# A change to a kernel

A Trainium2 kernel in Tile. Each change is traced through the code before it is run; then its result is given, and at the end why.

## The inputs

From the reference program:

~~~python
D_MODEL = 4096
BATCH = 1
SEQ = 256
DEPTH = 2
N_MEM = 256
REC_WIDTH = 3 * D_MODEL // 4
XA_HEADS = 4
XA_HEAD_DIM = D_MODEL // (4 * XA_HEADS)
XA_WIDTH = XA_HEADS * XA_HEAD_DIM
IN_WIDTH = 2 * REC_WIDTH + 2 * XA_WIDTH
MIX_WIDTH = REC_WIDTH + XA_WIDTH
S5_GROUP = 16
S5_GROUPS = REC_WIDTH // S5_GROUP
S5_STATE = 64
S5_DT_MIN = 1e-3
S5_DT_MAX = 1e-1
LRU_BLOCK = 256
LRU_BLOCKS = REC_WIDTH // LRU_BLOCK
LRU_C = 8.0
CONV_W = 4
N_MIXERS = 2
N_A = (DEPTH + 1) // 2
N_B = DEPTH // 2
EPS = 1e-6
kernel_name = 'hybrid_s5_rglru_memxattn_sandwich'
~~~

The reference program's inputs, by name, type and shape:

~~~text
x: float32 [1, 256, 4096]
mem: float32 [1, 256, 4096]
w_in: float32 [2, 4096, 8192]
w_kv: float32 [2, 4096, 2048]
w_out: float32 [2, 4096, 4096]
pre_norm: float32 [2, 4096]
post_norm: float32 [2, 4096]
mem_norm: float32 [2, 4096]
s5_lam_re: float32 [1, 192, 64]
s5_lam_im: float32 [1, 192, 64]
s5_log_step: float32 [1, 192]
s5_b_re: float32 [1, 192, 64, 16]
s5_b_im: float32 [1, 192, 64, 16]
s5_c_re: float32 [1, 192, 16, 64]
s5_c_im: float32 [1, 192, 16, 64]
s5_d: float32 [1, 3072]
s5_w_glu: float32 [1, 3072, 3072]
s5_b_glu: float32 [1, 3072]
lru_conv_w: float32 [1, 4, 3072]
lru_conv_b: float32 [1, 3072]
lru_w_a: float32 [1, 12, 256, 256]
lru_b_a: float32 [1, 12, 256]
lru_w_x: float32 [1, 12, 256, 256]
lru_b_x: float32 [1, 12, 256]
lru_lam: float32 [1, 3072]
~~~

## The kernel

This version passes the check below. Parts that the changes do not touch are left out, as marked.

~~~python
from collections import deque
from contextlib import ExitStack
import numpy as np
import concourse.bass as bass
import concourse.tile as tile
from concourse import mybir
from concourse._compat import with_exitstack
from concourse.masks import make_identity
F32 = mybir.dt.float32
F32R = mybir.dt.float32r
I32 = mybir.dt.int32
AF = mybir.ActivationFunctionType
ALU = mybir.AluOpType
PSUM = bass.MemoryType.PSUM
DRAM = bass.MemoryType.DRAM
D = 4096
T = 256
E = 3072
XA = 1024
EPS = 1e-6
KD = D // 128
KE = E // 128
KX = XA // 128
NT = 96
BT = 48
TH = T // 2
MAGIC = 12582912.0
SM = {}
_o = 0
for _n, _w in (("pre", 2 * KD), ("post", 2 * KD), ("memg", 2 * KD), ("d", KE), ("bglu", KE),
               ("cw", 4 * KE), ("cb", KE), ("ba", KE), ("bx", KE), ("lam", KE)):
    SM[_n] = (_o, _w)
    _o += _w
SM_W = _o
def size(ap):
    n = 1
    for s in ap.shape[1:]:
        n *= s
    return n
class Trunk:
    def __init__(self, ctx, tc, I, out):
        self.tc, self.nc, self.I, self.out = tc, tc.nc, I, out
# ... lines 43 to 47 left out
        self.step = -6
        self.side = deque()
        self.steps = []
# ... lines 51 to 54 left out
    def _dve(self, c, n=512):
        self.dve_t += c
        if n <= 128 and self.pen:
            if self.pieces:
                self.fill()
            else:
                self.dve_t += self.pen
    def tt(self, out, a, b, op):
        self._dve(1.04 * size(out) + 70, size(out))
        self.nc.vector.tensor_tensor(out=out, in0=a, in1=b, op=op)
    def add(self, out, a, b):
        self.tt(out, a, b, ALU.add)
    def sub(self, out, a, b):
        self.tt(out, a, b, ALU.subtract)
    def mul(self, out, a, b):
        self.tt(out, a, b, ALU.mult)
    def stt(self, out, a, s, b, op0, op1):
        self._dve(1.04 * size(out) + 130, size(out))
        self.nc.vector.scalar_tensor_tensor(out=out, in0=a, scalar=s, in1=b, op0=op0, op1=op1)
    def ts(self, out, a, s1, op0, s2=None, op1=None):
        self._dve(0.55 * size(out) + 70, size(out))
        if op1 is None:
            self.nc.vector.tensor_scalar(out=out, in0=a, scalar1=s1, scalar2=None, op0=op0)
        else:
            self.nc.vector.tensor_scalar(out=out, in0=a, scalar1=s1, scalar2=s2, op0=op0, op1=op1)
    def vcopy(self, out, a):
        self._dve(0.7 * size(out) + 70)
        self.nc.vector.tensor_copy(out=out, in_=a)
    def recip(self, out, a):
        self._dve(7 * size(out) + 70)
        self.nc.vector.reciprocal(out=out, in_=a)
    def act(self, out, a, f=AF.Identity, **kw):
        self.act_t += 0.86 * size(out) + 110
        self.nc.scalar.activation(out=out, in_=a, func=f, **kw)
    def acopy(self, out, a):
        self.act_t += 0.86 * size(out) + 110
        self.nc.scalar.copy(out=out, in_=a)
    def mm(self, out, lhsT, rhs, start, stop, cost):
        self.pe_t += cost
        self.nc.tensor.matmul(out, lhsT=lhsT, rhs=rhs, start=start, stop=stop)
    def dma(self, out, in_):
        out, in_ = (a.bitcast(F32) if a.dtype == F32R else a for a in (out, in_))
        self.nc.sync.dma_start(out=out, in_=in_)
    def fill(self):
        if self.pieces:
            self.pieces.popleft()()
    def at(self, k, fn):
        self.due.setdefault(max(k, self.step + self.late), deque()).append(fn)
    def hook(self, i, fn):
        self.hooks.setdefault(i, []).append(fn)
    def setup(self):
        tc, ctx = self.tc, self.ctx
        P = lambda name, bufs, **kw: ctx.enter_context(tc.tile_pool(name=name, bufs=bufs, **kw))
        self.cpool = P("const", 1)
        self.wraw = P("wraw", 3)
        self.whi = P("whi", 6)
        self.wlo = P("wlo", 6)
        self.big = P("big", 1)
        self.ev = P("ev", 3)
        self.stp = P("st", 2)
        self.ps_acc = P("psacc", 4, space=PSUM)
        self.ps_x = P("psx", 3, space=PSUM)
        self.ps_m = P("psm", 1, space=PSUM)
        self.pm = self.ps_m.tile([128, 2, T], F32, name="pm")
        self.dram = P("dram", 1, space=DRAM)
        dt = lambda n, s, d=F32: self.dram.tile(s, d, name=n, tag=n)
# ... lines 121 to 125 left out
        self.sil = dt("sil", [KE, 128, T])
# ... lines 127 to 129 left out
        self.qd = [dt(f"qd{i}", [KX, 128, T]) for i in range(2)]
        self.sq = [dt(f"sqd{i}", [KX, 128, T]) for i in range(2)]
        self.kd = [dt(f"kd{i}", [KX, 128, T]) for i in range(2)]
        self.vd = [dt(f"vd{i}", [2, 128, XA]) for i in range(2)]
        c = self.cpool
        self.sm = c.tile([128, SM_W], F32, name="sm")
        self.ones = c.tile([128, 128], F32, name="ones")
        self.ident = c.tile([128, 128], F32, name="ident")
        self.n4sp = c.tile([128, KE], F32, name="n4sp")
        self.acc = c.tile([128, 2, T], F32, name="acc")
        self.rbx = c.tile([128, T], F32, name="rbx")
        self.rbm = c.tile([128, T], F32, name="rbm")
        self.colm = c.tile([128, 2], F32, name="colm")
        self.nc.vector.memset(self.ones, 1.0)
        make_identity(self.nc, self.ident)
    def small(self, name, i, n=1):
        o = SM[name][0] + i
        return self.sm[:, o:o + n]
    def acc_square(self, src, first):
        sq = self.stp.tile([128, 2, T], F32, name="sq", tag="sq", bufs=1)
        self.act(sq, src, AF.Square)
        if first:
            self.vcopy(self.acc, sq)
        else:
            self.add(self.acc, self.acc, sq)
    def rstd(self, rb, col, when, then=None):
        nc = self.nc
        st = {}
        def s0():
            ps = self.pm[:, 0, :]
            st["ps"] = ps
            for n in range(2):
                for j in range(2):
                    self.mm(ps[:, n:n + 1], self.acc[:, j, n * 128:n * 128 + 128], self.ones[:, 0:1],
                            j == 0, j == 1, 100)
        def s1():
            v = self.stp.tile([128, 8], F32, name="nv", tag="nv", bufs=2)
            st["v"] = v
            self.ts(v[:, 0:2], st["ps"][:, 0:2], 1.0 / D, ALU.mult, EPS, ALU.add)
            self.act(v[:, 2:4], v[:, 0:2], AF.Sqrt)
            self.act_t += 2700
        def s2():
            v = st["v"]
            self.recip(v[:, 4:6], v[:, 2:4])
            self.mul(v[:, 6:8], v[:, 4:6], v[:, 4:6])
            self.mul(v[:, 6:8], v[:, 6:8], v[:, 0:2])
            self.ts(v[:, 6:8], v[:, 6:8], -0.5, ALU.mult, 1.5, ALU.add)
            self.mul(col, v[:, 4:6], v[:, 6:8])
            dg = self.ev.tile([128, T], F32, name="dg", tag="e1")
            st["dg"] = dg
            for n in range(2):
                self.ts(dg[:, n * 128:n * 128 + 128], self.ident, col[:, n:n + 1], ALU.mult)
        def s3():
            ps = self.pm[:, 0, :]
            st["ps2"] = ps
            for n in range(2):
                self.mm(ps[:, n * 128:n * 128 + 128], self.ones, st["dg"][:, n * 128:n * 128 + 128],
                        True, True, 220)
        def s4():
            if rb is not None:
                self.vcopy(rb, st["ps2"])
            if then is not None:
                then()
        for i, f in zip((1, 2, 3, 5, 6), (s0, s1, s2, s3, s4)):
            self.at(when + i, f)
    def prep(self, src, gain, layer, dst, ks, square=False, last=False, rb=None, col=None):
        st = self.stp.tile([128, 2, T], F32, name="st", tag="st")
        for j, k in enumerate(ks):
            self.dma(st[:, j, :], src[k])
        def go():
            for j, k in enumerate(ks):
                g = self.small(gain, layer * KD + k)
                self.act(dst[:, 0, k, :], st[:, j, :], AF.Identity, scale=g)
                self.stt(dst[:, 1, k, :], st[:, j, :], g, dst[:, 0, k, :].bitcast(F32), ALU.mult, ALU.subtract)
            if square:
                self.acc_square(st, ks[0] == 0)
                if last:
                    self.rstd(rb, col, self.step + 1)
        return go
    def prep_phase(self, start, src, gain, layer, dst, square=False, rb=None, col=None, spacing=1):
        def load(c):
            if c >= KD // 2:
                return
            f = self.prep(src, gain, layer, dst(), (2 * c, 2 * c + 1), square, c == KD // 2 - 1, rb, col)
            def go():
                f()
                load(c + 2)
            self.hook(start + int(c * spacing), go)
        self.hook(start - 3, lambda: load(0))
        self.hook(start - 2, lambda: load(1))
    def add_phase(self, w, nm, ks, operand, evac, mc=4, kc=2, vproj=False, ready=lambda kg: True, m0=0,
                  whole=False):
        nkg = len(ks) // kc
        for mg in range(nm // mc):
            grp = {}
            for kg in range(nkg):
                self.steps.append(dict(w=w, idx=mg * nkg + kg, mg=mg, kg=kg, nkg=nkg, grp=grp, mc=mc, kc=kc,
                                       ks=ks[kg * kc:kg * kc + kc], operand=operand, evac=evac, v=vproj, m0=m0, whole=whole,
                                       ready=(lambda mg=mg, kg=kg: mg > 0 or ready(kg))))
    def load_w(self, i):
        if not 0 <= i < len(self.steps):
            return
        s = self.steps[i]
        raw = self.wraw.tile([128, 1024], F32, name="raw", tag="raw")
        self.dma(raw, s["w"][s["idx"]])
        s["raw"] = raw
    def split_w(self, i):
# ... lines 237 to 239 left out
        raw = s.pop("raw")
        s["hi"], s["lo"] = [], []
        for h in range(2):
            hi = self.whi.tile([128, 512], F32R, name="hi", tag="hi")
            lo = self.wlo.tile([128, 512], F32R, name="lo", tag="lo")
# ... lines 245 to 248 left out
            for j in range(np_):
                def piece(j=j, h=h, hi=hi, lo=lo, n=512 // np_):
                    c = slice(j * n, j * n + n)
                    r = slice(h * 512 + j * n, h * 512 + j * n + n)
                    self.sub(lo[:, c], raw[:, r], hi[:, c].bitcast(F32))
                self.pieces.append(piece)
    def mm_step(self, i):
        s = self.steps[i]
        if "custom" in s:
            s["custom"](s)
            return
        hi, lo = s["hi"], s["lo"]
        X = s["operand"]()
        grp, mc, kc = s["grp"], s["mc"], s["kc"]
        if s["kg"] == 0:
            if s["v"]:
                grp["acc"] = [self.ps_acc.tile([128, 512], F32, name="acc", tag="acc") for _ in range(2)]
            else:
                grp["acc"] = [self.ps_acc.tile([128, 2, T], F32, name="acc", tag="acc") for _ in range(mc // 2)]
        end = s["kg"] == s["nkg"] - 1
        order = [(kk, range(mc)) for kk in range(kc)]
        if end and not s["v"]:
            order = [(kk, (m,)) for m in range(mc) for kk in range(kc)]
        for kk, ms in order:
            k = s["ks"][kk]
            first = s["kg"] == 0 and kk == 0
            last = end and kk == kc - 1
            xh, xl = X[:, 0, k, :], X[:, 1, k, :]
            if s["v"]:
                wh, wl = hi[kk], lo[kk]
                for n in range(2):
                    a = grp["acc"][n]
                    r = slice(n * 128, n * 128 + 128)
                    self.mm(a, xh[:, r], wh, first, False, 217)
                    self.mm(a, xl[:, r], wh, False, False, 217)
                    self.mm(a, xh[:, r], wl, False, last, 217)
            else:
                for m in ms:
                    a = grp["acc"][m // 2][:, m % 2, :]
                    h, c = (kk * mc + m) // 4, (kk * mc + m) % 4 * 128
                    wh, wl = hi[h][:, c:c + 128], lo[h][:, c:c + 128]
                    self.mm(a, wh, xh, first and m % 2 == 0, False, 109)
                    self.mm(a, wh, xl, False, False, 109)
                    self.mm(a, wl, xh, False, last and m % 2 == 1, 109)
        if s["kg"] == s["nkg"] - 1:
            acc = grp["acc"]
            if s["v"]:
                for n in range(2):
                    self.at(self.step + 1 + 2 * n, lambda n=n: s["evac"](s["m0"] + s["mg"], n, acc[n]))
            else:
                if s["whole"]:
                    self.at(self.step + 1, lambda: s["evac"](s["mg"] * mc, acc, 0))
                for m in range(0 if s["whole"] else mc):
                    self.at(self.step + 1 + (max(0, m - 1) if mc != 4 else m), lambda m=m: s["evac"](s["m0"] + s["mg"] * mc + m, acc[m // 2][:, m % 2, :]))
        del s["hi"], s["lo"]
    def run_side(self):
        while self.side and self.dve_t < self.pe_t and self.act_t < self.pe_t:
            self.late = 1
            try:
                if next(self.side[0]) == "wait":
                    return
            except StopIteration:
                self.side.popleft()
            finally:
                self.late = 0
# ... lines 314 to 341 left out
    def e(self, tag, dt=F32):
        return self.ev.tile([128, T], dt, name=tag, tag=tag)
    def ev_u0(self, m, ps):
        u = self.e("e1")
        v = lambda t: t.rearrange("p (t e) -> p e t", e=2)
        self.mul(u.rearrange("p (e t) -> p e t", e=2), v(ps), v(self.rbx))
        def c():
            self.dma(self.uF[m], u)
            self.done.add(("u", m))
        self.at(self.step + 2, c)
    def ev_silu(self, dst):
        def f(m, ps):
            g, sg, o = self.e("e1"), self.e("e2"), self.e("e3")
            self.mul(g, ps, self.rbx)
            self.act(sg, g, AF.Sigmoid)
            self.at(self.step + 1, lambda: self.mul(o, g, sg))
            self.at(self.step + 2, lambda: self.dma(dst[m], o))
        return f
    def ev_row(self, dst, rb):
        def f(m, ps):
            o = self.e("e1")
            self.mul(o, ps, rb)
            self.at(self.step + 2, lambda: self.dma(dst[m], o))
        return f
    def ev_v(self, dst, tag="sq"):
        def f(half, n, ps):
            o = self.stp.tile([128, 2, T], F32, name=tag, tag=tag, bufs=1 if tag == "sq" else 2).rearrange("p a b -> p (a b)")
            self.act(o, ps, AF.Identity, scale=self.colm[:, n:n + 1])
            self.dma(dst[n, :, half * 512:half * 512 + 512], o)
        return f
    def put_mixed(self, X, k, y):
        self.acopy(X[:, 0, k, :], y)
        self.at(self.step + 1, lambda: self.sub(X[:, 1, k, :], y, X[:, 0, k, :].bitcast(F32)))
    def ev_glu(self, m, ps):
        st = self.stp.tile([128, 2, T], F32, name="st", tag="st")
        self.dma(st[:, 0, :], self.gF[m])
        self.dma(st[:, 1, :], self.sil[m])
        sg, y = self.e("e1"), self.e("e2")
        self.act(sg, ps, AF.Sigmoid, bias=self.small("bglu", m))
        def b():
            self.mul(y, sg, st[:, 0, :])
            self.mul(y, y, st[:, 1, :])
            self.put_mixed(self.B, m, y)
        self.at(self.step + 1, b)
    def ev_out(self, layer, m, accs, i, out, last):
        ps = accs[i]
        sq = self.stp.tile([128, 2, T], F32, name="sq", tag="sq", bufs=1)
        self.act(sq, ps, AF.Square)
        for j in range(2):
            out(m + j, ps[:, j, :], self.small("post", layer * KD + m + j))
        def b():
            if m == 0:
                self.vcopy(self.acc, sq)
            else:
                self.add(self.acc, self.acc, sq)
            if i == 0:
                self.ev_out(layer, m + 2, accs, 1, out, last)
            elif m == KD - 2:
                last()
        self.at(self.step + 1, b)
    def ev_out0(self, m, accs, i):
        def out(k, ps, g):
            o = self.e(("e1", "e2")[k % 2])
            self.act(o, ps, AF.Identity, scale=g)
            self.at(self.step + 2, lambda: self.dma(self.og[k], o))
        def last():
            self.rstd(self.rbx, self.colm2, self.step, then=self.boundary)
            self.boundary_begin()
            self.boundary_load(0)
            self.boundary_load(1)
        self.ev_out(0, m, accs, i, out, last)
    def boundary_begin(self):
        self.bdctx = ExitStack()
        self.bd = self.bdctx.enter_context(self.tc.tile_pool(name="bd", bufs=3))
        self.bdl = {}
    def boundary_load(self, c):
        if c >= KD // 2:
            return
        o = self.bd.tile([128, 2, T], F32, name="bo", tag="bo", bufs=2)
        for j in range(2):
            self.dma(o[:, j, :], self.og[2 * c + j])
        self.bdl[c] = o
    def boundary(self):
        self.B = self.big.tile([128, 2, KD, T], F32R, name="Bhn", tag="B")
        rb = self.rbx.unsqueeze(1).to_broadcast([128, 2, T])
        for c in range(KD // 2):
            r = {}
            def f0(c=c, r=r):
                o = self.bdl.pop(c)
                h = self.bd.tile([128, 2, T], F32, name="bh", tag="bh", bufs=4)
                r["h"] = h
                self.mul(h, o, rb)
                self.nc.gpsimd.dma_start(out=h, in_=self.I["x"][2 * c:2 * c + 2].rearrange("k p t -> p k t"),
                                         accum_op=ALU.add)
                self.boundary_load(c + 2)
            def f1(c=c, r=r):
                for j in range(2):
                    k = 2 * c + j
                    self.act(self.B[:, 0, k, :], r["h"][:, j, :], AF.Identity, scale=self.small("pre", KD + k))
                r["sq"] = self.bd.tile([128, 2, T], F32, name="bs", tag="bs", bufs=1)
                self.act(r["sq"], r["h"], AF.Square)
# ... lines 443 to 460 left out
    def set_rb(self):
        self.rbx = self.rbx2
        self.bdctx.close()
        self.lru_begin()
    def ev_g1(self, m, ps):
        st = self.stp.tile([128, 2, T], F32, name="st", tag="st")
        self.dma(st[:, 0, :], self.hs[m])
        g, sg = self.e("e1"), self.e("e2")
        self.mul(g, ps, self.rbx)
        self.act(sg, g, AF.Sigmoid)
        def b():
            self.mul(g, g, sg)
            self.mul(g, g, st[:, 0, :])
            self.put_mixed(self.A, m, g)
        self.at(self.step + 1, b)
    def ev_out1(self, m, accs, i):
        if m == 0:
            self.fin = self.big.tile([128, 2, KD, T], F32, name="Bfin", tag="B")
        def out(k, ps, g):
            self.act(self.fin[:, 0, k, :], ps, AF.Identity, scale=g)
            self.dma(self.fin[:, 1, k, :], self.h1[k])
        self.ev_out(1, m, accs, i, out, lambda: self.rstd(None, self.colm2, self.step, then=self.final))
    def final(self):
        k0 = 0
# ... lines 485 to 496 left out
    def poly(self, p, x, cs):
        self.ts(p, x, cs[0], ALU.mult, cs[1], ALU.add)
        for i, c in enumerate(cs[2:]):
            self.mul(p, p, x)
            self.fill()
            self.ts(p, p, c, ALU.add)
            self.fill()
            if i % 2:
                yield
# ... lines 506 to 581 left out
    def s5(self):
        I, at = self.I, self.at
        es = ExitStack()
        sp = es.enter_context(self.tc.tile_pool(name="s5", bufs=2))
        X0 = self.big.tile([128, 16384], F32, name="Bs5", tag="B")
        XN = BT * 2 * (TH + 1)
        X = X0[:, 0:XN].rearrange("p (n c t) -> p n c t", n=BT, c=2)
        tail = lambda o, n: X0[:, XN + o:XN + o + n]
        cf = sp.tile([128, 6 * NT], F32, name="cf", bufs=1)
        ar, ai, kr, nki, k2r, nk2i = (cf[:, i * NT:(i + 1) * NT] for i in range(6))
        A2 = sp.tile([128, NT, 2, 2], F32, name="A2", bufs=1)
# ... lines 593 to 644 left out
        d0s = [sp.tile([128, 128], F32, name=f"d0{i}", tag=f"d0{i}", bufs=1) for i in range(2)]
        W = [sp.tile([128, 1024], F32, name=f"W{i}", tag=f"W{i}", bufs=1) for i in range(2)] + [tail(2560, 1024)]
        W = [w.rearrange("p (i j c q) -> p i j c q", i=2, j=2, c=2) for w in W]
# ... lines 648 to 651 left out
        ps = self.ps_x.tile([128, 2, T], F32, name="psa", tag="x")
# ... lines 653 to 660 left out
        for f in self.s5_a_b(X0[:, 4096:], 0, KE // 2):
            yield f() if f else "wait"
        for _ in range(3):
            yield "wait"
        self.ab = deque(self.s5_a_b(tail(0, 3072), 12, 6) + self.s5_a_b(tail(0, 3072), 18, 6))
        self.nc.gpsimd.memset(X[:, :, :, 0:1], 0.0)
        st = {}
        def x_load(ct, w, u):
            u = u.rearrange("p (i t) -> p i t", i=2)
            src = self.uF[ct].rearrange("(i j c) (e t) -> j e c i t", i=2, j=2, e=2)
            for e, b in enumerate((self.bD, I["s5b"])):
                bv = b.rearrange("(i j c) t k q -> j t c i k q", i=2, j=2)
                for j in range(2):
                    r = slice(64 * j + 32 * e, 64 * j + 32 * e + 32)
                    self.dma(w[r, :, j], bv[j, ct])
                    self.dma(u[r], src[j, e])
            st["x", ct] = (w, u, self.step)
        def x_mm(blk, ct):
            w, u, _ = st.pop(("x", ct))
            for i in range(2):
                ps = self.ps_x.tile([128, 2, 2, TH], F32, name="psx", tag="x")
                for j in range(2):
                    for c in range(2):
                        self.mm(ps[:, j, c, :], w[:, i, j, c, :], u[:, i, :], True, True, 218)
                n = 4 * ct - blk * BT + 2 * i
                self.acopy(X[:, n:n + 2, :, 1:], ps)
        v4 = lambda t: t.rearrange("p (c j m) -> p c j m", c=2, j=4)
        def y_load(ct, part):
            s = st.setdefault(ct, {})
            if part == 0:
                s["craw"] = v4(tail(1536 + 256 * (ct % 2), 256))
                self.dma(s["craw"], I["s5c"][ct])
            elif part == 1:
                s["b2"] = v4(tail(2048 + 256 * (ct % 2), 256))
                self.dma(s["b2"], I["s5b2"][ct])
            else:
                s["u"] = sp.tile([128, T], F32, name="u", tag="u")
                self.dma(s["u"], self.uF[ct])
        def y_coef(ct):
            s = st[ct]
            P = v4(tail(3584, 256))
            Q = v4(sp.tile([128, 256], F32, name="cQ", tag="cQ", bufs=1))
            g = self.nc.gpsimd
            for i, (re, im) in enumerate(((kr, nki), (k2r, nk2i))):
                C = v4(tail(2560 + 512 * (ct % 2) + 256 * i, 256))
# ... lines 706 to 711 left out
        def d0_mm(ct):
            s = st[ct]
            d = self.pm[:, 0, 0:32]
            for k in range(2):
                for j in range(4):
                    self.mm(d[32 * j:32 * j + 32], s["b2"][:, k, j, :], s["C", 0][:, k, j, :], k == 0, k == 1, 66)
        def d0_copy(ct):
            d = d0s[ct % 2]
            for j in range(4):
                r = slice(32 * j, 32 * j + 32)
                self.acopy(d[r, r], self.pm[r, 0, 0:32])
# ... lines 723 to 735 left out
        def y_tasks(blk, ct, S):
# ... lines 737 to 740 left out
            def f3():
                self.stt(y.rearrange("p (t e) -> p e t", e=2), s["u"].rearrange("p (e t) -> p e t", e=2),
                         self.small("d", ct), s["y"], ALU.mult, ALU.add)
            def f4():
                self.act(w, y, AF.Square)
                self.act(w, w, AF.Identity, scale=0.044715, bias=self.ones[:, 0:1])
            def f8():
                r["h"] = sp.tile([128, T], F32R, name="gh", tag="gh", bufs=1)
                self.acopy(r["h"], y)
            def f9():
                gl = sp.tile([128, T], F32R, name="gl", tag="gl", bufs=1)
                self.sub(gl, y, r["h"].bitcast(F32))
                self.dma(self.gF[ct], y)
                self.dma(self.gHL[0, ct], r["h"])
                self.dma(self.gHL[1, ct], gl)
                self.done.add(("g", ct))
                del st[ct]
# ... lines 758 to 771 left out
        for blk in range(NT // BT):
# ... lines 773 to 790 left out
            for t in range(1, TH):
                m = sp.tile([128, BT, 2, 2], F32, name="m", tag="m")
# ... lines 793 to 808 left out
            S = self.step + 6
# ... lines 810 to 814 left out
    def s5_a_b(self, region, t0, n):
        tt = slice(t0, t0 + n)
        A, B, P, Q = (region[:, 128 * n * i:128 * n * i + 128 * n].rearrange("p (t k q) -> p t k q", k=2, q=64)
# ... lines 818 to 823 left out
        def load():
            self.dma(B, self.I["s5bc"][:, tt])
            for j, g, r in rows:
                self.dma(A[r].rearrange("p t k q -> p t (k q)"),
                         a5[j, g, tt].unsqueeze(0).to_broadcast([16, n, 128]))
        def add(h):
            self.sub(P[:, h, 0], P[:, h, 0], Q[:, h, 1])
            self.fill()
            self.add(P[:, h, 1], P[:, h, 1], Q[:, h, 0])
        def store():
            for j, g, r in rows:
                self.dma(b5[j, g, g, :, tt], P[r])
# ... lines 836 to 838 left out
    def seqfill(self):
        if self.pieces:
            self.fill()
        else:
            self._dve(130)
    def attention(self, layer, X):
        es = ExitStack()
        ap = es.enter_context(self.tc.tile_pool(name=f"att{layer}", bufs=2))
        L = {}
        def load(h):
            if h >= 4:
                return
            q = ap.tile([128, 2, T], F32, name="q", tag="q")
            k = ap.tile([128, 2, T], F32, name="k", tag="k")
            v = ap.tile([128, 2, T], F32, name="v", tag="v")
            s = ap.tile([128, 2, T], F32, name="s", tag="s")
            for j in range(2):
                self.dma(q[:, j], self.qd[layer][2 * h + j])
                self.dma(k[:, j], self.kd[layer][2 * h + j])
                self.dma(s[:, j], self.sq[layer][2 * h + j])
                self.dma(v[:, j], self.vd[layer][j, :, h * 256:h * 256 + 256])
            L[h] = (q, k, v, s)
        load(0)
        for _ in range(3):
            yield "wait"
        for h in range(4):
            load(h + 1)
            q, k, v, s = L.pop(h)
            ps = self.ps_x.tile([128, 2, T], F32, name="pss", tag="x")
# ... lines 868 to 871 left out
            p = ap.tile([128, 2, T], F32, name="p", tag="p", bufs=1)
            sc = ap.tile([128, 8], F32, name="sc", tag="sc")
# ... lines 874 to 888 left out
            pT = ap.tile([128, 2, T], F32, name="pT", tag="pT", bufs=1)
            pst = self.ps_x.tile([128, 2, T], F32, name="pst", tag="x")
# ... lines 891 to 899 left out
            pso = self.ps_x.tile([128, 2, T], F32, name="pso", tag="x")
# ... lines 901 to 912 left out
    def lru_setup(self):
        lam = self.small("lam", 0, KE)
        lp = self.lp
        s = [lp.tile([128, KE], F32, name=f"ls{i}", tag=f"ls{i}", bufs=1) for i in range(6)]
        ki = lp.tile([128, KE], I32, name="lki", tag="lki", bufs=1)
# ... lines 918 to 935 left out
    def lru_begin(self):
        self.lpctx = ExitStack()
        self.lp = self.lpctx.enter_context(self.tc.tile_pool(name="lru", bufs=2))
        self.side.append(self.lru_setup())
    def lru_block(self, b, G):
        lp, at = self.lp, self.at
        L = self.lru[b] = {}
        cw = lambda t, m: self.small("cw", t * KE + m)
        def load():
            L["u"] = lp.tile([128, 2, T], F32, name="u", tag="u", bufs=1)
            for j in range(2):
                self.dma(L["u"][:, j], self.uF[2 * b + j])
        def c0():
            L["xc"] = lp.tile([128, 2, T], F32, name="xc", tag="xc")
            for j in range(2):
                m = 2 * b + j
                self.act(L["xc"][:, j], L["u"][:, j], AF.Identity, scale=cw(3, m), bias=self.small("cb", m))
        def c1(j):
            xc, u = L["xc"][:, j], L["u"][:, j]
            for s in (1, 2, 3):
                self.stt(xc[:, s:], u[:, :T - s], cw(3 - s, 2 * b + j), xc[:, s:], ALU.mult, ALU.add)
                self.fill()
        def c2():
            L["xhl"] = lp.tile([128, 2, 2, T], F32R, name="xhl", tag="xhl", bufs=1)
            self.acopy(L["xhl"][:, 0], L["xc"])
        def c3():
            self.sub(L["xhl"][:, 1], L["xc"], L["xhl"][:, 0].bitcast(F32))
        def g0(m):
            i = 2 * b + m
            if m == 0:
                L["r"] = lp.tile([128, 2, T], F32, name="r", tag="r", bufs=1)
                L["ig"] = lp.tile([128, 2, T], F32, name="ig", tag="ig", bufs=1)
            r, ig = L["r"][:, m], L["ig"][:, m]
            self.act(r, L["ps"][0][:, m], AF.Sigmoid, bias=self.small("ba", i))
            self.act(ig, L["ps"][1][:, m], AF.Sigmoid, bias=self.small("bx", i))
            self.act(r, r, AF.Tanh, scale=self.n4sp[:, i:i + 1])
        def g1():
            L["q"] = lp.tile([128, 2, T], F32, name="q", tag="q", bufs=1)
            self.ts(L["q"], L["r"], -1.0, ALU.mult, 1.0, ALU.add)
            self.mul(L["xc"], L["ig"], L["xc"])
        def g2():
            self.act(L["ig"], L["r"], AF.Sqrt, scale=-1.0)
            self.act_t += 2700
            self.recip(L["q"][:, 0], L["q"][:, 0])
        def g3():
            self.recip(L["q"][:, 1], L["q"][:, 1])
        def g4():
            L["a"] = lp.tile([128, 2, T], F32, name="a", tag="a", bufs=1)
            self.stt(L["a"], L["r"], 1.0, L["q"], ALU.add, ALU.mult)
            self.fill()
            self.stt(L["ig"], L["q"], 2.0, L["ig"], ALU.mult, ALU.mult)
        def g5():
            self.nc.vector.memset(L["ig"][:, :, 0:1], 1.0)
            self.fill()
            self.mul(L["xc"], L["xc"], L["ig"])
        def g6():
            for m in range(2):
                self._dve(480)
                self.nc.vector.tensor_tensor_scan(out=L["r"][:, m], data0=L["a"][:, m], data1=L["xc"][:, m],
                                                  initial=0.0, op0=ALU.mult, op1=ALU.add)
        def g7():
            for m in range(2):
                self.dma(self.hs[2 * b + m], L["r"][:, m])
            del self.lru[b]
# ... lines 1000 to 1004 left out
    def gate_step(self, s):
        L = self.lru[s["idx"]]
        hi, lo = s["hi"], s["lo"]
        ps = [self.ps_x.tile([128, 2, T], F32, name="psg", tag="x") for _ in range(2)]
# ... lines 1009 to 1022 left out
    def build(self):
        I, nc = self.I, self.nc
        self.setup()
        c = self.cpool
        self.colm2 = c.tile([128, 2], F32, name="colm2")
        self.rbx2 = c.tile([128, T], F32, name="rbx2")
        self.dma(self.sm, I["small"])
        self.act(self.colm2, self.ones[:, 0:2])
        self.A = self.big.tile([128, 2, KD, T], F32R, name="A", tag="A")
        allk = list(range(KD))
        A, B = (lambda: self.A), (lambda: self.B)
        self.lru = {}
        mark = {}
        self.add_phase(I["w_u0a"], 8, allk, A, self.ev_u0, mc=8, kc=1)
        self.add_phase(I["w_u0b"], 4, allk, A, self.ev_u0, mc=2, kc=4, m0=8)
        self.add_phase(I["w_u0c"], KE - 12, allk, A, self.ev_u0, m0=12)
        self.add_phase(I["w_g0"], KE, allk, A, self.ev_silu(self.sil))
        self.add_phase(I["w_gq0"], KX, allk, A, self.ev_silu(self.sq[0]))
        self.add_phase(I["w_q0"], KX, allk, A, lambda m, ps: self.ev_row(self.qd[0], self.rbx)(m, ps))
        mark["k0"] = len(self.steps)
        self.add_phase(I["w_k0"], KX, allk, A, self.ev_row(self.kd[0], self.rbm))
        self.add_phase(I["w_v0"], KX, allk, A, self.ev_v(self.vd[0]), vproj=True)
        mark["k1"] = len(self.steps)
        self.add_phase(I["w_k1"], KX, allk, A, self.ev_row(self.kd[1], self.rbm))
        mark["glu"] = len(self.steps)
        self.add_phase(I["w_glu"], KE, list(range(KE)), A, self.ev_glu,
                       ready=lambda kg: ("gload", 2 * kg + 1) in self.done)
        mark["out0"] = len(self.steps)
        self.add_phase(I["w_out0"], KD, list(range(KE, KD)) + list(range(KE)), B, self.ev_out0, whole=True,
                       ready=lambda kg: ("att", 0) in self.done)
        mark["v1"] = len(self.steps)
        self.add_phase(I["w_v1"], KX, allk, A, self.ev_v(self.vd[1], "st"), vproj=True)
        mark["u1"] = len(self.steps)
        late = deque()
        def ev_u1(m, ps):
            late.append((m, ps))
            if len(late) == 1:
                self.at(self.step, turn)
        def turn():
            if self.rbx is self.rbx2:
                self.ev_row(self.uF, self.rbx)(*late.popleft())
            if late:
                self.at(self.step + 1, turn)
        self.add_phase(I["w_u1"], KE, allk, B, ev_u1)
        self.add_phase(I["w_gq1"], KX, allk, B, self.ev_silu(self.sq[1]))
        self.add_phase(I["w_q1"], KX, allk, B, lambda m, ps: self.ev_row(self.qd[1], self.rbx)(m, ps))
        mark["gate1"] = len(self.steps)
        self.add_phase(I["w_g1"], KE, allk, B, self.ev_g1)
        gates = [mark["u1"] + 46 + 13 * b for b in range(12)]
        for b in range(12):
            self.steps.insert(gates[b], dict(w=I["w_lru"], idx=b, custom=self.gate_step, ready=lambda: True))
            self.hook(gates[b] - 12, lambda b=b: self.lru_block(b, self.step + 12))
        mark["out1"] = len(self.steps)
        self.add_phase(I["w_out1"], KD, list(range(KE, KD)) + list(range(KE)), A, self.ev_out1, whole=True,
                       ready=lambda kg: ("att", 1) in self.done)
        self.prep_phase(-1, I["x"], "pre", 0, A, True, self.rbx, self.colm2, spacing=1.5)
        self.prep_phase(mark["k0"] - 14, I["mem"], "memg", 0, A, True, self.rbm, self.colm)
        self.prep_phase(mark["k1"] - 14, I["mem"], "memg", 1, A)
        def load_g(k):
            if ("gload", k) in self.done:
                return
            self.done.add(("gload", k))
            for s in range(2):
                self.dma(self.A[:, s, k, :], self.gHL[s, k])
        def try_g(k):
            if ("gload", k) in self.done:
                return
            if ("g", k) in self.done:
                load_g(k)
            else:
                self.at(self.step + 1, lambda: try_g(k))
        for k in range(KE):
            self.hook(mark["glu"] - 16 + k // 2 + 2, lambda k=k: try_g(k))
        def start_B():
            self.B = self.big.tile([128, 2, KD, T], F32R, name="Bmix", tag="B")
        def att0():
            start_B()
            while ("v", 0) not in self.done:
                yield "wait"
            yield from self.attention(0, B)
        self.side.append(self.s5())
        self.side.append(att0())
        def mem1():
            self.prep_phase(mark["out0"] + 8, I["mem"], "memg", 1, A, spacing=2)
        self.hook(mark["out0"] + 4, mem1)
        self.hook(mark["k1"] + 8, lambda: self.done.add(("v", 0)))
        def att1_begin():
            self.lpctx.close()
            self.side.append(self.attention(1, A))
# ... lines 1112 to 1114 left out
        self.mark = mark
        self.run()
@with_exitstack
def kernel_body(ctx: ExitStack, tc: tile.TileContext, I: dict, out: bass.AP):
    with tc.manual_schedule():
        Trunk(ctx, tc, I, out).build()
def lay(w, mc=4, kc=2):
    K, M = w.shape
    a = w.reshape(K // 128 // kc, kc, 128, M // 128 // mc, mc, 128).transpose(3, 0, 2, 1, 4, 5)
    return np.ascontiguousarray(a).reshape(-1, 128, kc * mc * 128)
def cols(v):
    return np.ascontiguousarray(v.reshape(-1, 128).T)
def layout(i):
    A = {k: np.asarray(v) for k, v in i.items()}
    r = {}
    r["x"] = np.ascontiguousarray(A["x"][0].T).reshape(KD, 128, T)
    r["mem"] = np.ascontiguousarray(A["mem"][0].T).reshape(KD, 128, T)
    for l in range(2):
        w = A["w_in"][l]
        if l == 0:
            r["w_u0a"] = lay(w[:, :1024], 8, 1)
            r["w_u0b"] = lay(w[:, 1024:1536], 2, 4)
            r["w_u0c"] = lay(w[:, 1536:E])
        else:
            r["w_u1"] = lay(w[:, :E])
        r[f"w_g{l}"] = lay(w[:, E:2 * E])
        r[f"w_q{l}"] = lay(w[:, 2 * E:2 * E + XA])
        r[f"w_gq{l}"] = lay(w[:, 2 * E + XA:])
        kv = A["w_kv"][l]
        r[f"w_k{l}"] = lay(kv[:, :XA])
        r[f"w_v{l}"] = lay(kv[:, XA:])
        o = A["w_out"][l]
        r[f"w_out{l}"] = lay(np.concatenate([o[E:], o[:E]], axis=0))
    r["w_glu"] = lay(A["s5_w_glu"][0])
    ga = np.stack([A["lru_w_a"][0], A["lru_w_x"][0]], axis=1)
    ga = ga.reshape(12, 2, 2, 128, 2, 128).transpose(0, 3, 1, 2, 4, 5)
    r["w_lru"] = np.ascontiguousarray(ga).reshape(12, 128, 1024)
    parts = {"pre": cols(A["pre_norm"]), "post": cols(A["post_norm"]), "memg": cols(A["mem_norm"]),
             "d": cols(A["s5_d"]), "bglu": cols(A["s5_b_glu"]), "cw": cols(A["lru_conv_w"]),
             "cb": cols(A["lru_conv_b"]), "ba": cols(A["lru_b_a"]), "bx": cols(A["lru_b_x"]),
# ... lines 1155 to 1176 left out
def build_nc(arrays):
    import concourse.bacc as _bacc
    nc = _bacc.Bacc("TRN2", target_bir_lowering=False, num_devices=1)
    I = {}
    for name, a in arrays.items():
        I[name] = nc.dram_tensor(f"in_{name}", a.shape, mybir.dt.from_np(a.dtype), kind="ExternalInput").ap()
    out = nc.dram_tensor("out_0", (KD, 128, T), F32, kind="ExternalOutput").ap()
    with tile.TileContext(nc) as tc:
        kernel_body(tc, I, out)
    return nc
def kernel(**inputs):
    from concourse.bass_utils import run_bass_kernel_spmd as _run
    arrays = layout(inputs)
    nc = build_nc(arrays)
    r = _run(nc, [{f"in_{k}": v for k, v in arrays.items()}], core_ids=[0])
    o = np.asarray(r.results[0]["out_0"])
    return np.ascontiguousarray(o.reshape(D, T).T).reshape(1, T, D)
~~~

## The check

Each version is built for the chip and then run in the instruction-level simulator with its race detector on. The run must end, and the outputs must be finite and agree with the reference within bounds. A version can fail by a data race, a semaphore race, a deadlock, NaN or inf, wrong values, a read of memory that it has not written, or a refusal by the build. The simulator fills memory that was never written with NaN and refuses most reads of bytes that still belong to an earlier tile. Tile gives a tile its slot at its first write; tiles of one tag take their slots in the order in which the code first writes them, while other ready work may be reordered; a deadlock over slots is found when the kernel is built.

## Change 1, to the kernel above

~~~diff
--- before.py
+++ after.py
@@ -32,6 +32,13 @@
     SM[_n] = (_o, _w)
     _o += _w
 SM_W = _o
+SHAPE = {"n8": (8, 1), "n2": (2, 4), "n4": (4, 2), "w2": (2, 4), "v": (4, 2)}
+def blocks(nm, form=None, n=0):
+    return ([(0, n, form)] if form else []) + [(n, nm - n, "w2")]
+FORMS = {"u0": [(0, 8, "n8"), (8, 4, "n2"), (12, KE - 12, "w2")], "g0": blocks(KE), "gq0": blocks(KX), "q0": blocks(KX),
+         "k0": blocks(KX, "n4", 4), "v0": [(0, KX, "v")], "k1": blocks(KX, "n4", 4),
+         "glu": blocks(KE, "n4", 4), "out0": blocks(KD), "v1": [(0, KX, "v")],
+         "u1": blocks(KE, "n4", 8), "gq1": blocks(KX), "q1": blocks(KX), "g1": blocks(KE), "out1": blocks(KD)}
 def size(ap):
     n = 1
     for s in ap.shape[1:]:
@@ -217,15 +224,23 @@
             self.hook(start + int(c * spacing), go)
         self.hook(start - 3, lambda: load(0))
         self.hook(start - 2, lambda: load(1))
-    def add_phase(self, w, nm, ks, operand, evac, mc=4, kc=2, vproj=False, ready=lambda kg: True, m0=0,
-                  whole=False):
-        nkg = len(ks) // kc
-        for mg in range(nm // mc):
-            grp = {}
-            for kg in range(nkg):
-                self.steps.append(dict(w=w, idx=mg * nkg + kg, mg=mg, kg=kg, nkg=nkg, grp=grp, mc=mc, kc=kc,
-                                       ks=ks[kg * kc:kg * kc + kc], operand=operand, evac=evac, v=vproj, m0=m0, whole=whole,
-                                       ready=(lambda mg=mg, kg=kg: mg > 0 or ready(kg))))
+    def add_phase(self, name, operand, evac, ks=None, whole=False, ready=lambda kg: True):
+        idx = 0
+        first = True
+        w = self.I["w_" + name]
+        for m0, nm, form in FORMS[name]:
+            mc, kc = SHAPE[form]
+            kk = ks or list(range(KD))
+            nkg = len(kk) // kc
+            for mg in range(nm // mc):
+                grp = {}
+                for kg in range(nkg):
+                    self.steps.append(dict(w=w, idx=idx, m=m0 + mg * mc, kg=kg, nkg=nkg, grp=grp, mc=mc, kc=kc,
+                                           ks=kk[kg * kc:kg * kc + kc], operand=operand, evac=evac, form=form,
+                                           whole=whole,
+                                           ready=(lambda kg=kg: ready(kg)) if first else (lambda: True)))
+                    idx += 1
+                first = False
     def load_w(self, i):
         if not 0 <= i < len(self.steps):
             return
@@ -259,48 +274,74 @@
             return
         hi, lo = s["hi"], s["lo"]
         X = s["operand"]()
-        grp, mc, kc = s["grp"], s["mc"], s["kc"]
+        grp, mc, kc, form = s["grp"], s["mc"], s["kc"], s["form"]
+        wide = form == "w2"
         if s["kg"] == 0:
-            if s["v"]:
-                grp["acc"] = [self.ps_acc.tile([128, 512], F32, name="acc", tag="acc") for _ in range(2)]
-            else:
-                grp["acc"] = [self.ps_acc.tile([128, 2, T], F32, name="acc", tag="acc") for _ in range(mc // 2)]
+            n = 2 if form == "v" else mc if wide else mc // 2
+            grp["acc"] = [self.ps_acc.tile([128, 2, T], F32, name="acc", tag="acc") for _ in range(n)]
+        acc = grp["acc"]
         end = s["kg"] == s["nkg"] - 1
         order = [(kk, range(mc)) for kk in range(kc)]
-        if end and not s["v"]:
+        if end and form != "v":
             order = [(kk, (m,)) for m in range(mc) for kk in range(kc)]
         for kk, ms in order:
             k = s["ks"][kk]
             first = s["kg"] == 0 and kk == 0
             last = end and kk == kc - 1
             xh, xl = X[:, 0, k, :], X[:, 1, k, :]
-            if s["v"]:
+            if form == "v":
                 wh, wl = hi[kk], lo[kk]
                 for n in range(2):
-                    a = grp["acc"][n]
+                    a = acc[n].rearrange("p a b -> p (a b)")
                     r = slice(n * 128, n * 128 + 128)
                     self.mm(a, xh[:, r], wh, first, False, 217)
                     self.mm(a, xl[:, r], wh, False, False, 217)
                     self.mm(a, xh[:, r], wl, False, last, 217)
-            else:
-                for m in ms:
-                    a = grp["acc"][m // 2][:, m % 2, :]
-                    h, c = (kk * mc + m) // 4, (kk * mc + m) % 4 * 128
-                    wh, wl = hi[h][:, c:c + 128], lo[h][:, c:c + 128]
+                continue
+            for m in ms:
+                h, c = (kk * mc + m) // 4, (kk * mc + m) % 4 * 128
+                wh, wl = hi[h][:, c:c + 128], lo[h][:, c:c + 128]
+                if wide:
+                    a = acc[m]
+                    self.mm(a, wh, X[:, :, k, :], first, False, 211)
+                    self.mm(a[:, 1, :], wl, xh, False, last, 105)
+                else:
+                    a = acc[m // 2][:, m % 2, :]
                     self.mm(a, wh, xh, first and m % 2 == 0, False, 109)
                     self.mm(a, wh, xl, False, False, 109)
                     self.mm(a, wl, xh, False, last and m % 2 == 1, 109)
-        if s["kg"] == s["nkg"] - 1:
-            acc = grp["acc"]
-            if s["v"]:
-                for n in range(2):
-                    self.at(self.step + 1 + 2 * n, lambda n=n: s["evac"](s["m0"] + s["mg"], n, acc[n]))
+        if end:
+            self.evacuate(s, acc)
+        del s["hi"], s["lo"]
+    def evacuate(self, s, acc):
+        m0, mc, evac = s["m"], s["mc"], s["evac"]
+        if s["form"] == "v":
+            for n in range(2):
+                self.at(self.step + 1 + 2 * n, lambda n=n: evac(m0 // 4, n, acc[n].rearrange("p a b -> p (a b)")))
+        elif s["form"] == "w2":
+            t = self.ev.tile([128, 2, T], F32, name="e0", tag="e0", bufs=1)
+            for m in range(mc):
+                self.at(self.step + 1 + (0 if s["whole"] else 2 * m), lambda m=m: self.acopy(t[:, m, :], acc[m][:, 1, :]))
+            def add(m):
+                self.add(t[:, m, :], t[:, m, :], acc[m][:, 0, :])
+            def both():
+                add(0)
+                add(1)
+                evac(m0, [t], 0)
+            def one(m):
+                add(m)
+                evac(m0 + m, t[:, m, :])
+            if s["whole"]:
+                self.at(self.step + 2, both)
             else:
-                if s["whole"]:
-                    self.at(self.step + 1, lambda: s["evac"](s["mg"] * mc, acc, 0))
-                for m in range(0 if s["whole"] else mc):
-                    self.at(self.step + 1 + (max(0, m - 1) if mc != 4 else m), lambda m=m: s["evac"](s["m0"] + s["mg"] * mc + m, acc[m // 2][:, m % 2, :]))
-        del s["hi"], s["lo"]
+                for m in range(mc):
+                    self.at(self.step + 2 + 2 * m, lambda m=m: one(m))
+        elif s["whole"]:
+            self.at(self.step + 1, lambda: evac(m0, acc, 0))
+        else:
+            for m in range(mc):
+                self.at(self.step + 1 + (max(0, m - 1) if mc != 4 else m),
+                        lambda m=m: evac(m0 + m, acc[m // 2][:, m % 2, :]))
     def run_side(self):
         while self.side and self.dve_t < self.pe_t and self.act_t < self.pe_t:
             self.late = 1
@@ -351,7 +392,8 @@
         self.at(self.step + 2, c)
     def ev_silu(self, dst):
         def f(m, ps):
-            g, sg, o = self.e("e1"), self.e("e2"), self.e("e3")
+            g, sg = self.e("e1"), self.e("e2")
+            o = self.ev.tile([128, T], F32, name="e3", tag="e3", bufs=2)
             self.mul(g, ps, self.rbx)
             self.act(sg, g, AF.Sigmoid)
             self.at(self.step + 1, lambda: self.mul(o, g, sg))
@@ -394,8 +436,8 @@
                 self.vcopy(self.acc, sq)
             else:
                 self.add(self.acc, self.acc, sq)
-            if i == 0:
-                self.ev_out(layer, m + 2, accs, 1, out, last)
+            if i + 1 < len(accs):
+                self.ev_out(layer, m + 2, accs, i + 1, out, last)
             elif m == KD - 2:
                 last()
         self.at(self.step + 1, b)
@@ -886,7 +928,7 @@
                 self.ts(p[:, l, :], p[:, l, :], sc[:, 6 + l:7 + l], ALU.mult)
             yield "wait"
             yield "wait"
-            pT = ap.tile([128, 2, T], F32, name="pT", tag="pT", bufs=1)
+            pT = p
             pst = self.ps_x.tile([128, 2, T], F32, name="pst", tag="x")
             for n in range(2):
                 for l in range(2):
@@ -1029,29 +1071,26 @@
         self.dma(self.sm, I["small"])
         self.act(self.colm2, self.ones[:, 0:2])
         self.A = self.big.tile([128, 2, KD, T], F32R, name="A", tag="A")
-        allk = list(range(KD))
         A, B = (lambda: self.A), (lambda: self.B)
         self.lru = {}
         mark = {}
-        self.add_phase(I["w_u0a"], 8, allk, A, self.ev_u0, mc=8, kc=1)
-        self.add_phase(I["w_u0b"], 4, allk, A, self.ev_u0, mc=2, kc=4, m0=8)
-        self.add_phase(I["w_u0c"], KE - 12, allk, A, self.ev_u0, m0=12)
-        self.add_phase(I["w_g0"], KE, allk, A, self.ev_silu(self.sil))
-        self.add_phase(I["w_gq0"], KX, allk, A, self.ev_silu(self.sq[0]))
-        self.add_phase(I["w_q0"], KX, allk, A, lambda m, ps: self.ev_row(self.qd[0], self.rbx)(m, ps))
+        self.add_phase("u0", A, self.ev_u0)
+        self.add_phase("g0", A, self.ev_silu(self.sil))
+        self.add_phase("gq0", A, self.ev_silu(self.sq[0]))
+        self.add_phase("q0", A, lambda m, ps: self.ev_row(self.qd[0], self.rbx)(m, ps))
         mark["k0"] = len(self.steps)
-        self.add_phase(I["w_k0"], KX, allk, A, self.ev_row(self.kd[0], self.rbm))
-        self.add_phase(I["w_v0"], KX, allk, A, self.ev_v(self.vd[0]), vproj=True)
+        self.add_phase("k0", A, self.ev_row(self.kd[0], self.rbm))
+        self.add_phase("v0", A, self.ev_v(self.vd[0]))
         mark["k1"] = len(self.steps)
-        self.add_phase(I["w_k1"], KX, allk, A, self.ev_row(self.kd[1], self.rbm))
+        self.add_phase("k1", A, self.ev_row(self.kd[1], self.rbm))
         mark["glu"] = len(self.steps)
-        self.add_phase(I["w_glu"], KE, list(range(KE)), A, self.ev_glu,
+        self.add_phase("glu", A, self.ev_glu, ks=list(range(KE)),
                        ready=lambda kg: ("gload", 2 * kg + 1) in self.done)
         mark["out0"] = len(self.steps)
-        self.add_phase(I["w_out0"], KD, list(range(KE, KD)) + list(range(KE)), B, self.ev_out0, whole=True,
+        self.add_phase("out0", B, self.ev_out0, ks=list(range(KE, KD)) + list(range(KE)), whole=True,
                        ready=lambda kg: ("att", 0) in self.done)
         mark["v1"] = len(self.steps)
-        self.add_phase(I["w_v1"], KX, allk, A, self.ev_v(self.vd[1], "st"), vproj=True)
+        self.add_phase("v1", A, self.ev_v(self.vd[1], "st"))
         mark["u1"] = len(self.steps)
         late = deque()
         def ev_u1(m, ps):
@@ -1063,20 +1102,20 @@
                 self.ev_row(self.uF, self.rbx)(*late.popleft())
             if late:
                 self.at(self.step + 1, turn)
-        self.add_phase(I["w_u1"], KE, allk, B, ev_u1)
-        self.add_phase(I["w_gq1"], KX, allk, B, self.ev_silu(self.sq[1]))
-        self.add_phase(I["w_q1"], KX, allk, B, lambda m, ps: self.ev_row(self.qd[1], self.rbx)(m, ps))
+        self.add_phase("u1", B, ev_u1)
+        self.add_phase("gq1", B, self.ev_silu(self.sq[1]))
+        self.add_phase("q1", B, lambda m, ps: self.ev_row(self.qd[1], self.rbx)(m, ps))
         mark["gate1"] = len(self.steps)
-        self.add_phase(I["w_g1"], KE, allk, B, self.ev_g1)
+        self.add_phase("g1", B, self.ev_g1)
         gates = [mark["u1"] + 46 + 13 * b for b in range(12)]
         for b in range(12):
             self.steps.insert(gates[b], dict(w=I["w_lru"], idx=b, custom=self.gate_step, ready=lambda: True))
             self.hook(gates[b] - 12, lambda b=b: self.lru_block(b, self.step + 12))
         mark["out1"] = len(self.steps)
-        self.add_phase(I["w_out1"], KD, list(range(KE, KD)) + list(range(KE)), A, self.ev_out1, whole=True,
+        self.add_phase("out1", A, self.ev_out1, ks=list(range(KE, KD)) + list(range(KE)), whole=True,
                        ready=lambda kg: ("att", 1) in self.done)
         self.prep_phase(-1, I["x"], "pre", 0, A, True, self.rbx, self.colm2, spacing=1.5)
-        self.prep_phase(mark["k0"] - 14, I["mem"], "memg", 0, A, True, self.rbm, self.colm)
+        self.prep_phase(mark["k0"] - 6, I["mem"], "memg", 0, A, True, self.rbm, self.colm)
         self.prep_phase(mark["k1"] - 14, I["mem"], "memg", 1, A)
         def load_g(k):
             if ("gload", k) in self.done:
@@ -1092,7 +1131,7 @@
             else:
                 self.at(self.step + 1, lambda: try_g(k))
         for k in range(KE):
-            self.hook(mark["glu"] - 16 + k // 2 + 2, lambda k=k: try_g(k))
+            self.hook(mark["glu"] - 8 + k // 4 + 2, lambda k=k: try_g(k))
         def start_B():
             self.B = self.big.tile([128, 2, KD, T], F32R, name="Bmix", tag="B")
         def att0():
@@ -1129,23 +1168,15 @@
     r = {}
     r["x"] = np.ascontiguousarray(A["x"][0].T).reshape(KD, 128, T)
     r["mem"] = np.ascontiguousarray(A["mem"][0].T).reshape(KD, 128, T)
+    W = {"glu": A["s5_w_glu"][0]}
     for l in range(2):
-        w = A["w_in"][l]
-        if l == 0:
-            r["w_u0a"] = lay(w[:, :1024], 8, 1)
-            r["w_u0b"] = lay(w[:, 1024:1536], 2, 4)
-            r["w_u0c"] = lay(w[:, 1536:E])
-        else:
-            r["w_u1"] = lay(w[:, :E])
-        r[f"w_g{l}"] = lay(w[:, E:2 * E])
-        r[f"w_q{l}"] = lay(w[:, 2 * E:2 * E + XA])
-        r[f"w_gq{l}"] = lay(w[:, 2 * E + XA:])
-        kv = A["w_kv"][l]
-        r[f"w_k{l}"] = lay(kv[:, :XA])
-        r[f"w_v{l}"] = lay(kv[:, XA:])
-        o = A["w_out"][l]
-        r[f"w_out{l}"] = lay(np.concatenate([o[E:], o[:E]], axis=0))
-    r["w_glu"] = lay(A["s5_w_glu"][0])
+        w, kv, o = A["w_in"][l], A["w_kv"][l], A["w_out"][l]
+        W[f"u{l}"], W[f"g{l}"] = w[:, :E], w[:, E:2 * E]
+        W[f"q{l}"], W[f"gq{l}"] = w[:, 2 * E:2 * E + XA], w[:, 2 * E + XA:]
+        W[f"k{l}"], W[f"v{l}"] = kv[:, :XA], kv[:, XA:]
+        W[f"out{l}"] = np.concatenate([o[E:], o[:E]], axis=0)
+    for n, w in W.items():
+        r["w_" + n] = np.concatenate([lay(w[:, m * 128:(m + c) * 128], *SHAPE[f]) for m, c, f in FORMS[n]])
     ga = np.stack([A["lru_w_a"][0], A["lru_w_x"][0]], axis=1)
     ga = ga.reshape(12, 2, 2, 128, 2, 128).transpose(0, 3, 1, 2, 4, 5)
     r["w_lru"] = np.ascontiguousarray(ga).reshape(12, 128, 1024)
~~~

### Trace

1. The diff, hunk by hunk.
- `SHAPE`, `blocks`, `FORMS`: block tables; `w2` is mc=2, kc=4.
- `add_phase`: step dicts with a running `idx`, keys `m` and `form`.
- `mm_step`: PSUM tag `acc`; new wide matmul of 512 columns.
- `evacuate`: new `ev` tag `e0`, bufs=1, 2 KiB; ACT copy plus DVE add.
- `ev_silu`: tag `e3` goes from 3 to 2 buffers.
- `ev_out`: chain follows `len(accs)`.
- attention: `pT = p`.
- `build`: phase calls; the `k0` prep starts at -6 instead of -14; `try_g` hooks at `glu - 8 + k // 4 + 2`.
- `layout`: weights concatenated per form.

2. Do weight tiles and indices agree? `lay` gives output group major, kg inner. For u0: n8 gives 1*32 steps, n2 gives 2*8, w2 gives 6*8, 96 in all, as before. `idx += 1` runs in the same order as `for m, c, f in FORMS[n]`. glu: 12 + 10*6 = 72, formerly 6*12 = 72. Every form has mc*kc = 8, so raw tiles stay 1024 wide and all marks stay put. In w2, kk=3, m=1 gives h=(6+1)//4=1, c=384, inside a 512-wide half. For v0, `m0 // 4` gives 0 and 1, the former mg. These agree.

3. Is the wide matmul legal and right? `self.mm(a, wh, X[:, :, k, :], first, False, 211)` has moving shape [128,2,256], 512 columns, and output of 512 fp32, exactly one 2 KiB bank. The Trainium skill's PSUM page sets that limit and says the first flag clears bits over the whole bank. Here one start matmul writes both halves, then `a[:, 1, :]` receives wl*xh without start and adds. Half 0 holds wh*xh; half 1 holds wh*xl + wl*xh. Each m has its own tile, so no second start clears a partial sum. The end order (m outer, kk outer start only at kg 0) keeps that. The add takes `t` from SBUF and `acc[m][:, 0, :]` from PSUM, one PSUM input, so the VectorE rule holds.

4. PSUM slots, four of tag `acc`. n8 takes 0 to 3, ends at E, evacuates m at E+1+max(0,m-1), finished at E+7. n2 groups start at E+1 and E+9 on slots 0 and 1, as before. The first w2 at E+17 takes slots 2 and 3, the next at E+25 takes 0 and 1. A w2 group finishes its reads at end+4; its slots are wanted again at end+9. For glu, with 6 steps a group, they are wanted at end+7. Both close.

5. `e0` with one buffer. Non-whole: copy m=0 at +1, add and evac at +2, copy m=1 at +3, add at +4. The next group's copy is at +9, or +7 in glu. Whole: copies at +1, add and `ev_out` at +2, reading `t` at once. Who keeps `t` longer? `ev_u1` puts it in `late`. u1 starts with 8 outputs as n4, ending at u1+15 and u1+31, using PSUM as before. The third group must reuse slots at u1+32 in both versions, so the passing schedule has to have begun draining by then. m=8 arrives at u1+41, m=9 at u1+43, after the last n4 output at u1+35; `self.at(self.step, turn)` serves each in its step. The next `e0` write is at u1+48. No cycle is visible.

6. In-place overwrite of A before k0. The last q0 group now reads k=4kg..4kg+3 at k0-8+kg. Prep c writes k=2c,2c+1 at k0-6+c. c=0: read at -8, written at -6; c=7: read at -5, written at +1; c=15: read at -1, written at +9. The k0 first group is n4 and reads chunk c at k0+c, six steps after its write. Closed by `"k0": blocks(KX, "n4", 4)`.

7. Is `rbm` ready at the first k0 evacuation? The last prep runs at k0+9 and calls `rstd(rb, col, self.step + 1)`, so s4 is at k0+10+6 = k0+16. The first n4 group ends at k0+15 and evacuates m=0 at k0+16. Same step. Which is first? `at` appends to a deque per step; s4 was appended at k0+9, the evacuation at k0+15. With first-in, first-out draining, the `vcopy(rb, ...)` precedes the `mul`. The loop in `run` is left out, so the margin is zero but the printed append order is right. `colm` serves v0, much later.

8. `pm` is shared by `rstd` and `d0_mm`. The rstd for memory moves eight steps later. Could `d0_mm` fall between s0 and s1 or s3 and s4? The step at which the side generator reaches its y tasks depends on left-out lines of s5 and y_tasks; nothing printed shows a collision. This remains a risk for wrong values.

9. k1 prep: v0's last group is kc=2, 16 steps, and the start at k1-14 remains two behind. `try_g`: k1's last group reads k at glu-8+k//4, the load is at glu-6+k//4. k=23 loads at glu-1 at the earliest; the first n4 group is gated by `("gload", 2 * kg + 1)`, with kg up to 11 covering 23. It closes.

10. glu into out0, the faster reader. The last glu group ends at out0-1; m=23 evacuates at out0+3, `b` at +4, the low part's sub at +5. out0 kg=7 reads k=20..23 at out0+7. Margin two steps. g1 into out1: same distances, sub at out1+5, read at out1+7. `mem1` starts on A at out0+8, after glu's reads.

11. g1 reads `hs` earlier: pair 0 evacuates about ten steps into g1, with gate 0 far behind at u1+46; pair 11 comes near u1+268, gate 11 at u1+189. Fine. `ev_out` with one acc: `i + 1 < len(accs)` is false, m=KD-2 gives `last()` at end+3, as formerly.

12. `pT = p`. The normalised `p` is consumed by the transposes into `pst`, one whole tile allocated before the n loop. If all four transposes precede the copy, aliasing is safe. The copy is in left-out attention lines, so its place cannot be confirmed.

13. Space. ev grows by 2048 - 1024 = 1024 bytes. Fixed pools: const about 8032, weights 36864, big 131072, ev 10240, st 6208, sum 192416. Attention adds 16384 + 2048 + 64 = 18496, giving 210912, below about 212,800. The printed s5 tiles add about 19712, giving 212128, also below, with about 700 bytes left; left-out s5 lines prevent a confirmed total.

14. Weighing. No certain fault appears. The riskiest new access is the k0 evacuation's read of `rbm` at k0+16, closed by s4 entering that step's deque first. Remaining doubts are the s5 space, the transpose aliasing and `pm` timing, each in unseen lines. The forecast is a pass.

Verdict before the run: it passes the check (chance of passing: 76 in 100).

### Result

The version passed the check. It also gave the right result on a Trainium2 chip.

## Why change 1 passed

A near version deadlocked:

~~~text
DeadlockException: Deadlock detected!
Tile acc_1530 (needed by I-1533, InstMatmult from kernel.py::101) is waiting for a slot of tag 'acc' (without tag= or offset=, a tile's tag is its name) of pool 'psacc' (bufs=4); all of that tag's slots are held by acc_1529, acc_178, acc_179, acc_180.
Tile hi_1578 (needed by I-1580, InstTensorCopy from kernel.py::98) is waiting for a slot of tag 'hi' (without tag= or offset=, a tile's tag is its name) of pool 'whi' (bufs=6); all of that tag's slots are held by hi_1467, hi_1470, hi_1508, hi_1511, hi_1547, hi_1550.
[cut]
~~~

From that version to this one:

~~~diff
--- before.py
+++ after.py
@@ -33,11 +33,11 @@
     _o += _w
 SM_W = _o
-SHAPE = {"n8": (8, 1), "n4": (4, 2), "w2": (2, 4), "v": (4, 2)}
+SHAPE = {"n8": (8, 1), "n2": (2, 4), "n4": (4, 2), "w2": (2, 4), "v": (4, 2)}
 def blocks(nm, form=None, n=0):
     return ([(0, n, form)] if form else []) + [(n, nm - n, "w2")]
-FORMS = {"u0": blocks(KE, "n8", 8), "g0": blocks(KE), "gq0": blocks(KX), "q0": blocks(KX),
+FORMS = {"u0": [(0, 8, "n8"), (8, 4, "n2"), (12, KE - 12, "w2")], "g0": blocks(KE), "gq0": blocks(KX), "q0": blocks(KX),
          "k0": blocks(KX, "n4", 4), "v0": [(0, KX, "v")], "k1": blocks(KX, "n4", 4),
          "glu": blocks(KE, "n4", 4), "out0": blocks(KD), "v1": [(0, KX, "v")],
-         "u1": blocks(KE, "n4", 4), "gq1": blocks(KX), "q1": blocks(KX), "g1": blocks(KE), "out1": blocks(KD)}
+         "u1": blocks(KE, "n4", 8), "gq1": blocks(KX), "q1": blocks(KX), "g1": blocks(KE), "out1": blocks(KD)}
 def size(ap):
     n = 1
~~~

The tightest place is the handover after the first u0 group. The n8 form holds all four `acc` slots. Its outputs leave at `self.step + 1 + (max(0, m - 1) if mc != 4 else m)`: with end step E, outputs 0 and 1 go at E+1, 2 and 3 at E+2 and E+3, the last at E+7. Only one slot is therefore free when the next group starts at E+1.

The near version went straight from n8 to w2, which takes `mc` = 2 tiles. acc_1529 got one slot, likely the first n8 tile's. acc_1530 waited while acc_178, acc_179 and acc_180 stayed held: the evacuations that would free them come in later steps, behind weight splits whose `hi` slots stay held until the matmuls that need acc_1530 have run. The `hi` wait is likely the same jam seen from the weight splits.

Here `(8, 4, "n2")` gives groups of `mc // 2` = 1 tile, at E+1 and E+9. The first w2 starts at E+17, after the last n8 read at E+7. The deciding rule is the slot rule in the message plus the evacuation steps in the code, under `tc.manual_schedule()`, which makes each engine issue its instructions in the order written.

The other changed value, u1's n4 count from 4 to 8, moves the first reuse of u1's own slots from u1+24 to u1+32. The message does not reach it; not run separately.

The trace in hindsight. The forecast was right. Step 4 decided it: it placed n2 at E+1 and E+9, w2 at E+17 and the n8 evacuations' end at E+7, though it leaned on "as before" instead of saying that only one slot is free at E+1. Step 5 is false in "The next `e0` write is at u1+48": a gate step is inserted at u1+46, so that group ends at u1+48 and the copy is at u1+49; harmless. Steps 7 (order within a step in run), 8, 12 and 13 (unseen s5 lines) rested on left-out lines. The pass settles the space, the `pm` timing, the `rbm` order and the `pT = p` aliasing for this build. The byte sums recount correctly.

To carry over. When a change alters how many PSUM tiles a group takes, count at each change of form the slots already evacuated when the next group starts against the tiles it claims at once.
